# A change to a kernel

A Trainium2 kernel in Tile for eight cores. Each change is traced through the code before it is run; then its result is given, and at the end why.

## The inputs

From the reference program:

~~~python
D_MODEL = 1024
BATCH = 1
SEQ = 256
DEPTH = 1
CHUNK = 64
SB_BLOCK = 128
SB_HEADS = 8
SB_HEAD_DIM = 64
SB_WIDTH = SB_HEADS * SB_HEAD_DIM
RET_HEADS = 8
RET_QK_DIM = 64
RET_V_DIM = 128
RET_QK_WIDTH = RET_HEADS * RET_QK_DIM
RET_V_WIDTH = RET_HEADS * RET_V_DIM
IN_COLS = 3 * SB_WIDTH + 2 * RET_QK_WIDTH + 2 * RET_V_WIDTH
N_BRANCHES = 2
ROPE_BASE = 10000.0
N_GROUPS = 4
EXPERTS_PER_GROUP = 4
N_EXPERTS = N_GROUPS * EXPERTS_PER_GROUP
TOP_K_IN_GROUP = 2
D_FF_EXPERT = 512
EPS = 1e-6
kernel_name = "hybrid_stickbreak_retention_hmoe"
_drawn_inputs = setup_float32
def setup_float32(seed: int = 0) -> dict:
    key = jax.random.key(0)
    ks = jax.random.split(key, 20)
    f32 = jnp.float32
    def w(k, shape, fan_in):
        return jax.random.normal(k, shape, f32) * (fan_in ** -0.5)
    def gain(k, shape):
        return 1.0 + 0.02 * jax.random.normal(k, shape, f32)
    L = DEPTH
    return {
        "x": jax.random.normal(ks[0], (BATCH, SEQ, D_MODEL), f32),
        "norm_mix_g": gain(ks[1], (L, D_MODEL)),
        "w_in": w(ks[2], (L, D_MODEL, IN_COLS), D_MODEL),
        "w_gate": w(ks[3], (L, D_MODEL, N_BRANCHES * D_MODEL), D_MODEL),
        "b_gate": 0.02 * jax.random.normal(ks[4], (L, N_BRANCHES * D_MODEL), f32),
        "w_sb_out": w(ks[5], (L, SB_WIDTH, D_MODEL), SB_WIDTH),
        "w_ret_out": w(ks[6], (L, RET_V_WIDTH, D_MODEL), RET_V_WIDTH),
        "ret_norm_g": gain(ks[7], (L, RET_V_WIDTH)),
        "w_out": w(ks[8], (L, D_MODEL, D_MODEL), D_MODEL),
        "norm_ffn_g": gain(ks[9], (L, D_MODEL)),
        "w_group_router": w(ks[10], (L, D_MODEL, N_GROUPS), D_MODEL),
        "b_group_router": 0.01 * jax.random.normal(ks[11], (L, N_GROUPS), f32),
        "w_expert_router": w(ks[12], (L, D_MODEL, N_EXPERTS), D_MODEL),
        "b_expert_router": 0.01 * jax.random.normal(ks[13], (L, N_EXPERTS), f32),
        "w_exp_gate": w(ks[14], (L, N_EXPERTS, D_MODEL, D_FF_EXPERT), D_MODEL),
        "w_exp_up": w(ks[15], (L, N_EXPERTS, D_MODEL, D_FF_EXPERT), D_MODEL),
        "w_exp_down": w(ks[16], (L, N_EXPERTS, D_FF_EXPERT, D_MODEL), D_FF_EXPERT),
        "norm_final_g": gain(ks[17], (D_MODEL,)),
    }
def setup_float32(seed=0):
    import zlib
    import numpy as np
    out = dict(_drawn_inputs(seed))
    spreads = {}
    factors = {'b_gate': 4.699,
     'ret_norm_g': 22.508,
     'b_group_router': 32.787,
     'b_expert_router': 28.134,
     'norm_final_g': 8.255,
     'norm_ffn_g': 7.38}
    for name, (base, spread) in spreads.items():
        noise = np.random.default_rng([zlib.crc32(name.encode()), seed]).standard_normal(out[name].shape)
        drawn = base * np.exp(spread * noise) if base else spread * noise
        out[name] = __import__('jax').numpy.asarray(drawn.astype(out[name].dtype))
    for name, factor in factors.items():
        out[name] = (out[name] * factor).astype(out[name].dtype)
    return out
def setup_inputs():
    return {k: jnp.asarray(v).astype(jnp.bfloat16) for k, v in setup_float32(0).items()}
~~~

## The kernel

This version passes the check below. Lines that stand in the diff are not repeated here, as marked.

~~~python
import ml_dtypes
import numpy as np
import concourse.bass as bass
from concourse import mybir
F32 = mybir.dt.float32
F32R = mybir.dt.float32r
BF16 = mybir.dt.bfloat16
ALU = mybir.AluOpType
ACTF = mybir.ActivationFunctionType
AX = mybir.AxisListType
GROUPS = [list(range(8))]
EPS = 1e-6
ALL8 = ("core_a", "core_b", "hbm")
LNEXP = "natural_log_exp_and_others"
def input_shard_spec():
    return {
        "w_sb_out": (None, None, ALL8),
        "w_ret_out": (None, None, ALL8),
        "w_exp_gate": (None, "hbm", None, ("core_a", "core_b")),
        "w_exp_up": (None, "hbm", None, ("core_a", "core_b")),
        "w_exp_down": (None, "hbm", ("core_a", "core_b"), None),
    }
def _pack(f, dt):
    fo, cols, off = {}, [], 0
    for k, v in f.items():
        fo[k] = (off, off + v.shape[1])
        off += v.shape[1]
        cols.append(v)
    return np.ascontiguousarray(np.concatenate(cols, 1).astype(dt)), fo
def _tables():
    half = 32
    inv = 10000.0 ** (-np.arange(half, dtype=np.float32) / half)
    ang = np.arange(256, dtype=np.float32)[None, :] * inv[:, None].astype(np.float32)
    cos, sin = np.cos(ang), np.sin(ang)
    c64 = np.concatenate([cos, cos], 0)
    s64 = np.concatenate([sin, sin], 0)
    f = {"cos": np.concatenate([c64, c64 * 0.125], 0), "sin": np.concatenate([s64, s64 * 0.125], 0)}
    ftab, fo = _pack(f, np.float32)
    s = np.arange(256)[:, None]
    t = np.arange(256)[None, :]
    dist = np.where(s // 64 <= t // 64, np.abs(t - s), 1e9)
    swap = np.zeros((128, 128))
    for d in range(128):
        swap[d, (d + 64) % 128] = 1.0
    i = np.arange(128)
    b = {
        "nmask": np.where(i[:, None] < i[None, :], 0.0, -1e30),
        "ntri": np.where(i[:, None] >= i[None, :], -1.0, 0.0),
        "swap": swap,
        "dist": np.concatenate([dist[:128, :], dist[128:, 128:]], 1),
    }
    btab, bo = _pack(b, ml_dtypes.bfloat16)
    ident = np.ascontiguousarray(np.eye(128).astype(ml_dtypes.bfloat16))
    lg = np.log(1.0 - 2.0 ** (-5.0 - np.arange(8, dtype=np.float64))).astype(np.float32)
    lgt = np.ascontiguousarray(np.repeat(lg[:, None], 128, 1))
    sel = np.zeros((8, 16, 8, 128), np.float32)
    for c in range(8):
        for i in range(8):
            sel[c, (c % 2) * 8 + i, i, :] = 1.0
    sel = np.ascontiguousarray(sel.reshape(128, 1024).astype(ml_dtypes.bfloat16))
    return ftab, fo, btab, bo, ident, lgt, sel
def kernel(tc, ins, outs):
    nc = tc.nc
    PSUM = bass.MemoryType.PSUM
    ftab, fo, btab, bo, idt, lgt, selt = _tables()
    fdram = nc.inline_tensor(ftab, "ftab")
    bdram = nc.inline_tensor(btab, "btab")
# ... lines 68 to 118 stand in the diff
        nc.gpsimd.dma_start(gfin[:], ins["norm_final_g"].rearrange("(p j) -> p j", j=8))
        wrb = sb.tile([128, 8, 20], BF16, name="wrb")
        nc.gpsimd.dma_start(wrb[:, :, 0:4], ins["w_group_router"][0].rearrange("(p j) c -> p j c", j=8))
        nc.gpsimd.dma_start(wrb[:, :, 4:20], ins["w_expert_router"][0].rearrange("(p j) c -> p j c", j=8))
        rbb = sb.tile([32, 20], BF16, name="rbb")
        nc.gpsimd.dma_start(rbb[:, 0:4], ins["b_group_router"][0:1, :].partition_broadcast(32))
# ... lines 125 to 305 stand in the diff
            nc.vector.tensor_scalar(out=gt[:, s, :], in0=gt[:, s, :], scalar1=bgf[:, s:s + 1], scalar2=-80.0, op0=ALU.add, op1=ALU.max)
# ... lines 307 to 314 stand in the diff
            nc.tensor.transpose(xop[:, j, :], xov[:, j, :], identb[0:32, 0:32])
        xoT = sb.tile([128, 8, 32], F32, name="xoT")
        nc.scalar.copy(xoT[:], xop[:])
        wrf = sb.tile([128, 8, 20], F32, name="wrf")
# ... lines 319 to 338 stand in the diff
        nc.vector.tensor_copy(msend[:, :, 0, :], mixv)
        nc.vector.tensor_tensor(out=msend[:, :, 1, :], in0=mixv, in1=msend[:, :, 0, :], op=ALU.subtract)
        mall = sb.tile([128, 8, 64], BF16, name="mall")
# ... lines 342 to 348 stand in the diff
                nc.tensor.matmul(hp[:, c].rearrange("p v t -> p (v t)"), wof[:, r, :].rearrange("p (k j) -> p j k", j=8)[:, c, :], mall[:, r, :], start=r == 0, stop=r == 7)
        h = sb.tile([128, 8, 32], F32, name="h")
        hf_ = h[:].rearrange("p c t -> p (c t)")
        nc.vector.tensor_tensor(out=h[:], in0=hp[:, :, 0, :], in1=xoT[:], op=ALU.add)
        nc.vector.tensor_tensor(out=h[:], in0=h[:], in1=hp[:, :, 1, :], op=ALU.add)
        hsq = sb.tile([128, 8, 32], F32R, name="hsq")
        nc.scalar.activation(hsq[:], h[:], ACTF.Square)
        ssp = bank(5, [128, 32], name="ssp")
        for c in range(8):
            nc.tensor.matmul(ssp[:], onesm[:], hsq[:, c, :], start=c == 0, stop=c == 7)
        hrst = sb.tile([128, 32], F32, name="hrst")
        nc.scalar.activation(hrst[:], ssp[:], ACTF.Ln, scale=1.0, bias=epst[:])
        nc.scalar.activation(hrst[:], hrst[:], ACTF.Exp, scale=-0.5)
        hg = sb.tile([128, 8, 32], F32, name="hg")
        nc.vector.tensor_tensor(out=hg[:], in0=h[:], in1=gffnf[:].unsqueeze(2).to_broadcast([128, 8, 32]), op=ALU.mult)
        hn = sb.tile([128, 8, 32], F32, name="hn")
        nc.vector.tensor_tensor(out=hn[:], in0=hg[:], in1=hrst[:].unsqueeze(1).to_broadcast([128, 8, 32]), op=ALU.mult)
        hsnd = sb.tile([128, 9, 32], BF16, name="hsnd")
        nc.gpsimd.memset(hsnd[:, 8, :], 0.0)
        nc.scalar.copy(hsnd[:, 0:8, :], hn[:])
        lgp = bank(6, [32, 20], name="lgp")
        for c in range(8):
            nc.tensor.matmul(lgp[:], hn[:, c, :], wrf[:, c, :], start=c == 0, stop=c == 7)
        lo = sb.tile([32, 20], F32, name="lo")
        nc.vector.tensor_tensor(out=lo[:], in0=lgp[:], in1=rbb[:], op=ALU.add)
        gm = sb.tile([32, 1], F32, name="gm")
        nc.vector.tensor_reduce(out=gm[:], in_=lo[:, 0:4], axis=AX.X, op=ALU.max)
        ngm = sb.tile([32, 1], F32, name="ngm")
        nc.vector.tensor_scalar(out=ngm[:], in0=gm[:], scalar1=-1.0, scalar2=None, op0=ALU.mult)
        ge = sb.tile([32, 4], F32, name="ge")
        gs = sb.tile([32, 1], F32, name="gs")
        nc.scalar.activation(ge[:], lo[:, 0:4], ACTF.Exp, bias=ngm[:], accum_out=gs[:])
        goff = sb.tile([32, 4], F32, name="goff")
        nc.vector.tensor_scalar(out=goff[:], in0=lo[:, 0:4], scalar1=gm[:], scalar2=-1e30, op0=ALU.is_lt, op1=ALU.mult)
        msk = sb.tile([32, 4, 4], F32, name="msk")
        nc.vector.tensor_tensor(out=msk[:], in0=lo[:, 4:20].rearrange("p (g e) -> p g e", g=4), in1=goff[:].unsqueeze(2).to_broadcast([32, 4, 4]), op=ALU.add)
        mskf = msk[:].rearrange("p g e -> p (g e)")
        top = sb.tile([32, 8], F32, name="top")
        nc.vector.max(top[:], mskf)
        nv1 = sb.tile([32, 1], F32, name="nv1")
        nc.vector.tensor_scalar(out=nv1[:], in0=top[:, 0:1], scalar1=-1.0, scalar2=None, op0=ALU.mult)
        ee = sb.tile([32, 16], F32, name="ee")
        nc.scalar.activation(ee[:], mskf, ACTF.Exp, bias=nv1[:])
        cmb = sb.tile([32, 16], F32, name="cmb")
        s2 = sb.tile([32, 1], F32, name="s2")
        nc.vector.scalar_tensor_tensor(out=cmb[:], in0=mskf, scalar=top[:, 1:2], in1=ee[:], op0=ALU.is_ge, op1=ALU.mult, accum_out=s2[:])
        den = sb.tile([32, 1], F32, name="den")
        nc.vector.tensor_tensor(out=den[:], in0=s2[:], in1=gs[:], op=ALU.mult)
        nc.vector.reciprocal(den[:], den[:])
        nc.vector.tensor_scalar(out=cmb[:], in0=cmb[:], scalar1=den[:], scalar2=None, op0=ALU.mult)
        cTp = bank(7, [16, 32], name="cTp")
        nc.tensor.transpose(cTp[:], cmb[:], idf[:])
        nc.vector.tensor_copy(hsnd[0:16, 8, :], cTp[:])
        nc.scalar.preload_act_table_set("silu_and_others")
        hall = sb.tile([128, 8, 288], BF16, name="hall", tag="xh")
# ... lines 404 to 410 stand in the diff
        for pr in range(8):
            cbp = bank(6 + pr % 2, [128, 256], name="cbp")
            nc.tensor.matmul(cbp[:], sel[:, pr, :], cT, start=True, stop=True)
            nc.scalar.copy(cb[:, pr, :], cbp[:])
        hid = []
        for pr in range(9):
            if pr < 8:
                gu = bank(4 + pr % 2, [128, 2, 256], name="gu")
                for u, wt_ in enumerate((wg, wu)):
                    for c in range(8):
                        nc.tensor.matmul(gu[:, u, :], wt_[:, pr, c, :], hall[:, :, c * 32:(c + 1) * 32], start=c == 0, stop=c == 7)
                sl = sb.tile([128, 256], F32, name="sl", tag="sl", bufs=2)
                nc.scalar.activation(sl[:], gu[:, 0, :], ACTF.Silu)
                pu = sb.tile([128, 256], F32, name="pu", tag="pu", bufs=2)
                nc.vector.tensor_tensor(out=pu[:], in0=gu[:, 1, :], in1=sl[:], op=ALU.mult)
                hd = sb.tile([128, 256], BF16, name="hd", tag="hd", bufs=3)
                nc.vector.tensor_tensor(out=hd[:], in0=pu[:], in1=cb[:, pr, :], op=ALU.mult)
                hid.append(hd)
            if pr > 0:
                q = pr - 1
                wdv = wd[:, q, :].rearrange("p (k j) -> p j k", j=8)
                for c in range(8):
                    nc.tensor.matmul(yT[c // 2][:, c % 2].rearrange("p s t -> p (s t)"), wdv[:, c, :], hid[q][:], start=(q == 0 and c % 2 == 0), stop=q == 7, skip_group_check=True)
        ysend = sb.tile([128, 8, 8, 32], BF16, name="ysend")
        for b in range(4):
            dst = ysend[:, :, 2 * b:2 * b + 2, :].rearrange("p s c t -> p c s t")
            if b % 2:
                nc.scalar.copy(dst, yT[b][:])
            else:
                nc.vector.tensor_copy(dst, yT[b][:])
        nc.scalar.preload_act_table_set(LNEXP)
        yred = sb.tile([128, 256], BF16, name="yred")
        with tc.collective(replica_groups=GROUPS, shared_outs=[yred[:]], shared_ins=[ysend[:]], sems=1) as cc:
            (recv,) = cc.sems
            inc = cc.remote_dma_broadcast_einops(yred[:], ysend[:].rearrange("p s c t -> p s (c t)"), remote_sem=recv, reduce="R p S f -> S p f", op=ALU.add)
            cc.wait_inc(recv, inc, acquire=[yred[:]], acquire_for_writing=[ysend[:]])
        o = sb.tile([128, 8, 32], F32, name="o")
        of_ = o[:].rearrange("p c t -> p (c t)")
        nc.vector.tensor_tensor(out=of_, in0=hf_, in1=yred[:], op=ALU.add)
        osq = sb.tile([128, 8, 32], F32R, name="osq")
        nc.scalar.activation(osq[:], o[:], ACTF.Square)
        osp = bank(4, [128, 32], name="osp")
        for c in range(8):
            nc.tensor.matmul(osp[:], onesm[:], osq[:, c, :], start=c == 0, stop=c == 7)
        orst = sb.tile([128, 32], F32, name="orst")
        nc.scalar.activation(orst[:], osp[:], ACTF.Ln, scale=1.0, bias=epst[:])
        nc.scalar.activation(orst[:], orst[:], ACTF.Exp, scale=-0.5)
        og = sb.tile([128, 8, 32], F32, name="og")
        nc.vector.tensor_tensor(out=og[:], in0=o[:], in1=gfin[:].unsqueeze(2).to_broadcast([128, 8, 32]), op=ALU.mult)
        ob = sb.tile([128, 8, 32], BF16, name="ob")
        nc.vector.tensor_tensor(out=ob[:], in0=og[:], in1=orst[:].unsqueeze(1).to_broadcast([128, 8, 32]), op=ALU.mult)
        otp = bank(5, [32, 8, 128], BF16, name="otp")
        for c in range(8):
            nc.tensor.transpose(otp[:, c, :], ob[:, c, :], identb)
        fo_ = sb.tile([32, 1024], BF16, name="fo_")
        nc.vector.tensor_copy(fo_[:].rearrange("t (k j) -> t j k", j=8), otp[:])
        fall = sb.tile([32, 8, 1024], BF16, name="fall", tag="big")
        with tc.collective(replica_groups=GROUPS, shared_outs=[fall[:]], sems=1) as cc:
            (recv,) = cc.sems
            inc = cc.remote_dma_broadcast_einops(fall[:], fo_[:], remote_sem=recv, repeat="R p f -> S p R f")
            cc.wait_inc(recv, inc, acquire=[fall[:]])
        nc.sync.dma_start(outs[0][0].rearrange("(r t) n -> t r n", t=32), fall[:])
~~~

## The check

Each version is built for the chip and then run in the instruction-level simulator with its race detector on. The run must end, and the outputs must be finite and agree with the reference within bounds. A version can fail by a data race, a semaphore race, a deadlock, NaN or inf, wrong values, a read of memory that it has not written, or a refusal by the build. The simulator fills memory that was never written with NaN and refuses most reads of bytes that still belong to an earlier tile. Tile gives a tile its slot at its first write; tiles of one tag take their slots in the order in which the code first writes them, while other ready work may be reordered; a deadlock over slots is found when the kernel is built.

## Change 1, to the kernel above

~~~diff
--- before.py
+++ after.py
@@ -68,51 +68,248 @@
     idram = nc.inline_tensor(idt, "idt")
     sdram = nc.inline_tensor(selt, "seltab")
     ldram = nc.inline_tensor(lgt, "lgt")
-    with tc.tile_pool(name="sb", bufs=1) as sb, tc.tile_pool(name="ps", bufs=1, space=PSUM) as ps:
+    ACT, DVE, PE, SP = (mybir.EngineType.Activation, mybir.EngineType.DVE, mybir.EngineType.PE, mybir.EngineType.SP)
+    with tc.tile_pool(name="sb", bufs=1) as sb, tc.tile_pool(name="ps", bufs=1, space=PSUM) as ps, tc.manual_schedule(engines={ACT, DVE, PE, SP}):
         def bank(i, shape, dt=F32, name=None):
             return ps.tile(shape, dt, tag=f"b{i}", name=name)
         x = sb.tile([128, 2, 1024], BF16, name="x", tag="xh")
-        for t in range(2):
-            nc.sync.dma_start(x[:, t, :], ins["x"][0, t * 128:(t + 1) * 128, :])
+        nc.sync.dma_start(x[:, 0, :], ins["x"][0, 0:128, :])
         identt = sb.tile([128, 128], BF16, name="identt")
         nc.scalar.dma_start(identt[:], idram[:, :])
+        nc.sync.dma_start(x[:, 1, :], ins["x"][0, 128:256, :])
         identb = identt[:]
         nc.scalar.preload_act_table_set(LNEXP)
         gmix = sb.tile([128, 8], BF16, name="gmix")
-        nc.gpsimd.dma_start(gmix[:], ins["norm_mix_g"][0].rearrange("(p j) -> p j", j=8))
+        nc.scalar.dma_start(gmix[:], ins["norm_mix_g"][0].rearrange("(p j) -> p j", j=8))
         spid = nc.sync.partition_id()
         w = sb.tile([128, 8, 832], BF16, name="w")
         win = ins["w_in"][0].rearrange("(p j) c -> p j c", j=8)
         wga = ins["w_gate"][0].rearrange("(p j) c -> p j c", j=8)
-        for i in range(2):
-            nc.sync.dma_start(w[:, :, 64 * i:64 + 64 * i], win[:, :, bass.ds(spid * 64 + 1536 + 512 * i, 64)])
-        for i in range(3):
-            nc.sync.dma_start(w[:, :, 128 + 64 * i:192 + 64 * i], win[:, :, bass.ds(spid * 64 + 512 * i, 64)])
-        for i in range(2):
-            nc.sync.dma_start(w[:, :, 320 + 128 * i:448 + 128 * i], win[:, :, bass.ds(spid * 128 + 2560 + 1024 * i, 128)])
+        def ld(dst, n, src, off):
+            nc.sync.dma_start(w[:, :, dst:dst + n], src[:, :, bass.ds(spid * n + off, n)])
+        ld(0, 64, win, 1536)
+        ld(64, 64, win, 2048)
         ft = sb.tile([128, ftab.shape[1]], F32, name="ft")
-        nc.scalar.dma_start(ft[:], fdram[:, :])
+        ld(128, 64, win, 0)
+        ld(192, 64, win, 512)
+        nc.sync.dma_start(ft[:], fdram[:, :])
         bt = sb.tile([128, btab.shape[1]], BF16, name="bt")
-        nc.gpsimd.dma_start(bt[:], bdram[:, :])
-        gpid = nc.gpsimd.partition_id()
-        lg = sb.tile([128, 1], F32, name="lg")
-        nc.gpsimd.dma_start(lg[:], ldram[bass.ds(gpid, 1), :].rearrange("a p -> p a"))
-        xo = sb.tile([32, 1024], BF16, name="xo")
-        nc.gpsimd.dma_start(xo[:], ins["x"][0, bass.ds(gpid * 32, 32), :])
-        gro = sb.tile([128, 1], BF16, name="gro")
-        nc.gpsimd.dma_start(gro[:], ins["ret_norm_g"][0, bass.ds(gpid * 128, 128)].rearrange("(p a) -> p a", a=1))
-        bg = sb.tile([128, 2], BF16, name="bg")
-        for sec in range(2):
-            nc.gpsimd.dma_start(bg[:, sec:sec + 1], ins["b_gate"][0, bass.ds(gpid * 128 + sec * 1024, 128)].rearrange("(p a) -> p a", a=1))
-        for i in range(2):
-            nc.sync.dma_start(w[:, :, 576 + 128 * i:704 + 128 * i], wga[:, :, bass.ds(spid * 128 + 1024 * i, 128)])
+        nc.sync.dma_start(bt[:], bdram[:, :])
+        ld(448, 128, win, 3584)
+        ld(256, 64, win, 1024)
+        ld(320, 128, win, 2560)
+        ld(576, 128, wga, 0)
+        ld(704, 128, wga, 1024)
         wrt = sb.tile([128, 8, 128], BF16, name="wrt")
         nc.sync.dma_start(wrt[:], ins["w_ret_out"][0].rearrange("(h d) c -> d h c", d=128))
         wsb = sb.tile([128, 8, 128], BF16, name="wsb")
         for q in range(2):
             nc.sync.dma_start(wsb[q * 64:q * 64 + 64], ins["w_sb_out"][0].rearrange("(h d) c -> d h c", d=64))
         wof = sb.tile([128, 8, 1024], BF16, name="wof")
-        nc.sync.dma_start(wof[:], ins["w_out"][0].rearrange("(r p) c -> p r c", p=128))
+        wosrc = ins["w_out"][0].rearrange("(r p) c -> p r c", p=128)
+        wg = sb.tile([128, 8, 8, 128], BF16, name="wg")
+        wu = sb.tile([128, 8, 8, 128], BF16, name="wu")
+        wd = sb.tile([128, 8, 1024], BF16, name="wd")
+        def ld_out(q):
+            nc.sync.dma_start(wof[:, 2 * q:2 * q + 2], wosrc[:, 2 * q:2 * q + 2])
+        def ld_exp(u):
+            q, k = divmod(u, 3)
+            es = slice(q * 2, q * 2 + 2)
+            if k == 0:
+                nc.sync.dma_start(wg[:, es], ins["w_exp_gate"][0, es].rearrange("e (p j) f -> p e j f", j=8))
+            elif k == 1:
+                nc.sync.dma_start(wu[:, es], ins["w_exp_up"][0, es].rearrange("e (p j) f -> p e j f", j=8))
+            else:
+                nc.sync.dma_start(wd[:, es], ins["w_exp_down"][0, es].rearrange("e f n -> f e n"))
+        def gate(ap):
+            tc.keep_in_program_order(nc.gpsimd.memset(ap, 0.0))
+        ones = sb.tile([128, 128], F32, name="ones")
+        nc.gpsimd.memset(ones[:], 1.0)
+        onesr = sb.tile([128, 128], F32R, name="onesr")
+        nc.gpsimd.tensor_copy(onesr[:], ones[:])
+        epst = sb.tile([128, 1], F32, name="epst")
+        nc.vector.memset(epst[:], EPS)
+        warm = sb.tile([128, 256], BF16, name="warm")
+        nc.vector.memset(warm[:], 0.0)
+        nones = sb.tile([128, 128], BF16, name="nones")
+        nc.vector.memset(nones[:], -1.0)
+        gpid = nc.gpsimd.partition_id()
+        lg = sb.tile([128, 1], F32, name="lg")
+        nc.gpsimd.dma_start(lg[:], ldram[bass.ds(gpid, 1), :].rearrange("a p -> p a"))
+        gro = sb.tile([128, 1], BF16, name="gro")
+        nc.gpsimd.dma_start(gro[:], ins["ret_norm_g"][0, bass.ds(gpid * 128, 128)].rearrange("(p a) -> p a", a=1))
+        onesm = sb.tile([128, 128], F32R, name="onesm")
+        onesv = sb.tile([128, 128], F32R, name="onesv")
+        nc.vector.tensor_scalar(out=onesv[:], in0=ones[:], scalar1=1.0 / 128, scalar2=None, op0=ALU.mult)
+        nc.vector.tensor_scalar(out=onesm[:], in0=ones[:], scalar1=1.0 / 1024, scalar2=None, op0=ALU.mult)
+        fr = lambda k: ft[:, fo[k][0]:fo[k][1]]
+        br = lambda k: bt[:, bo[k][0]:bo[k][1]]
+        wup = bank(7, [128, 256], name="wup")
+        for i in range(14):
+            nc.tensor.matmul(wup[:], warm[:, 0:128], warm[:], start=True, stop=True)
+        sqs = sb.tile([128, 1024], BF16, name="sqs")
+        ss = sb.tile([128, 2], F32, name="ss")
+        gmixf = sb.tile([128, 8], F32, name="gmixf")
+        nc.vector.tensor_copy(gmixf[:], gmix[:])
+        xT = sb.tile([128, 8, 256], F32R, name="xT")
+        xv = x[:].rearrange("p t (k j) -> p t j k", j=8)
+        xp = [bank(q, [128, 2, 256], BF16, name=f"xp{q}") for q in range(4)]
+        for t in range(2):
+            for j in range(8):
+                nc.tensor.transpose(xp[j // 2][:, j % 2, t * 128:(t + 1) * 128], xv[:, t, j, :], identb)
+        nc.scalar.activation(sqs[:], x[:, 0, :], ACTF.Square, accum_out=ss[:, 0:1])
+        for q in range(3):
+            nc.vector.tensor_tensor(out=xT[:, 2 * q:2 * q + 2, :], in0=xp[q][:], in1=gmixf[:, 2 * q:2 * q + 2].unsqueeze(2).to_broadcast([128, 2, 256]), op=ALU.mult)
+        for j in range(2):
+            nc.scalar.activation(xT[:, 6 + j, :], xp[3][:, j, :], ACTF.Copy, scale=gmixf[:, 6 + j:7 + j])
+        nc.scalar.activation(sqs[:], x[:, 1, :], ACTF.Square, accum_out=ss[:, 1:2])
+        rstd = sb.tile([128, 2], F32, name="rstd")
+        rstd2 = sb.tile([128, 2], F32, name="rstd2")
+        wr = sb.tile([128, 8, 960], F32R, name="wr", tag="big")
+        wsrc = w[:, :, 0:128].rearrange("p j (s h d) -> p j s h d", s=2, h=2)
+        wdst = wr[:, :, 832:960].rearrange("p j (s h d) -> p j s h d", s=2, h=2)
+        for s in range(2):
+            nc.vector.tensor_copy(wr[:, :, s * 64:s * 64 + 64], w[:, :, s * 64:s * 64 + 64])
+        for s in range(2):
+            nc.gpsimd.tensor_copy(wdst[:, :, s, 1, :], wsrc[:, :, s, 0, :])
+            nc.scalar.activation(wdst[:, :, s, 0, :], wsrc[:, :, s, 1, :], ACTF.Copy, scale=-1.0)
+        swapr = sb.tile([128, 128], F32R, name="swapr")
+        nc.gpsimd.tensor_copy(swapr[:], br("swap"))
+        nc.scalar.activation(rstd[:], ss[:], ACTF.Ln, scale=1.0 / 1024, bias=epst[:])
+        nc.scalar.activation(rstd2[:], rstd[:], ACTF.Exp, scale=-1.0)
+        nc.scalar.activation(rstd[:], rstd[:], ACTF.Exp, scale=-0.5)
+        diag = sb.tile([128, 2, 128], F32R, name="diag")
+        for t in range(2):
+            nc.vector.tensor_scalar(out=diag[:, t, :], in0=identb, scalar1=rstd[:, t:t + 1], scalar2=None, op0=ALU.mult)
+        nc.scalar.activation(wr[:, :, 128:192], w[:, :, 128:192], ACTF.Copy, scale=0.125)
+        nc.vector.tensor_copy(wr[:, :, 192:256], w[:, :, 192:256])
+        def feat(out, lo, n):
+            for j in range(8):
+                nc.tensor.matmul(out, wr[:, j, lo:lo + n], xT[:, j, :], start=j == 0, stop=j == 7)
+        qkp = bank(4, [128, 256], name="qkp")
+        qrp = bank(6, [128, 256], name="qrp")
+        feat(qkp[:], 0, 128)
+        feat(qrp[:], 832, 128)
+        rbp = bank(5, [128, 256], name="rbp")
+        nc.tensor.matmul(rbp[:], onesr[:], diag[:].rearrange("p t n -> p (t n)"), start=True, stop=True)
+        rb = sb.tile([128, 256], F32, name="rb")
+        nc.scalar.copy(rb[:], rbp[:])
+        dec = sb.tile([128, 384], F32, name="dec")
+        nc.scalar.activation(dec[:], br("dist"), ACTF.Exp, scale=lg[:])
+        t1 = sb.tile([128, 256], F32, name="t1")
+        nc.vector.tensor_tensor(out=t1[:], in0=qkp[:], in1=fr("cos"), op=ALU.mult)
+        t2 = sb.tile([128, 256], F32, name="t2")
+        nc.vector.tensor_tensor(out=t2[:], in0=qrp[:], in1=fr("sin"), op=ALU.mult)
+        qkr = sb.tile([128, 256], F32R, name="qkr")
+        nc.vector.tensor_tensor(out=qkr[:], in0=t1[:], in1=t2[:], op=ALU.add)
+        decr = sb.tile([128, 384], F32, name="decr")
+        nc.gpsimd.tensor_tensor(out=decr[:, 0:256], in0=dec[:, 0:256], in1=rb[:], op=ALU.mult)
+        nc.gpsimd.tensor_tensor(out=decr[:, 256:384], in0=dec[:, 256:384], in1=rb[:, 128:256], op=ALU.mult)
+        skp = bank(0, [64, 2, 256], name="skp")
+        feat(skp[:, 0, :], 128, 64)
+        feat(skp[:, 1, :], 192, 64)
+        swp = bank(1, [128, 256], name="swp")
+        nc.tensor.matmul(swp[:], swapr[:], qkr[:], start=True, stop=True)
+        krs = sb.tile([64, 256], F32R, name="krs")
+        nc.scalar.copy(krs[:], swp[0:64, :])
+        nc.vector.tensor_copy(wr[:, :, 448:512], w[:, :, 448:512])
+        nc.scalar.copy(wr[:, :, 512:576], w[:, :, 512:576])
+        sk = sb.tile([64, 2, 256], BF16, name="sk")
+        nc.vector.tensor_tensor(out=sk[:], in0=skp[:], in1=rb[0:64, :].unsqueeze(1).to_broadcast([64, 2, 256]), op=ALU.mult)
+        rgp = bank(3, [128, 256], name="rgp")
+        feat(rgp[:], 448, 128)
+        scp = bank(4, [128, 384], name="scp")
+        nc.tensor.matmul(scp[:, 0:256], krs[:, 0:128], qkr[0:64, :], start=True, stop=True)
+        nc.tensor.matmul(scp[:, 256:384], krs[:, 128:256], qkr[0:64, 128:256], start=True, stop=True)
+        zp = bank(2, [128, 384], name="zp")
+        nc.tensor.matmul(zp[:, 0:256], sk[:, 1, 0:128], sk[:, 0, :], start=True, stop=False, skip_group_check=True)
+        nc.tensor.matmul(zp[:, 256:384], sk[:, 1, 128:256], sk[:, 0, 128:256], start=False, stop=False, skip_group_check=True)
+        nc.tensor.matmul(zp[:, 0:128], identb, br("nmask"), start=False, stop=False, skip_group_check=True)
+        nc.tensor.matmul(zp[:, 256:384], identb, br("nmask"), start=False, stop=True, skip_group_check=True)
+        nc.vector.tensor_copy(wr[:, :, 256:320], w[:, :, 256:320])
+        nc.vector.tensor_copy(wr[:, :, 320:448], w[:, :, 320:448])
+        rgs = sb.tile([128, 256], F32, name="rgs")
+        nc.vector.tensor_tensor(out=rgs[:], in0=rgp[:], in1=rb[:], op=ALU.mult)
+        rgc = sb.tile([128, 256], F32, name="rgc")
+        nc.vector.tensor_scalar(out=rgc[:], in0=rgs[:], scalar1=-80.0, scalar2=None, op0=ALU.max)
+        sT = sb.tile([128, 384], F32R, name="sT")
+        nc.vector.tensor_tensor(out=sT[:], in0=scp[:], in1=decr[:], op=ALU.mult)
+        za = sb.tile([128, 384], F32, name="za")
+        nc.scalar.activation(za[:], zp[:], ACTF.Abs)
+        nc.scalar.activation(za[:], za[:], ACTF.Exp, scale=-1.0)
+        nc.scalar.activation(za[:], za[:], ACTF.Ln, bias=1.0)
+        tkp = bank(7, [128, 2, 256], name="tkp")
+        for t in range(2):
+            for j in range(8):
+                nc.tensor.matmul(tkp[:, t, :], xT[:, j, t * 128:(t + 1) * 128], wr[:, j, 192:448], start=j == 0, stop=j == 7)
+        nc.scalar.activation(rgc[:], rgc[:], ACTF.Exp, scale=-1.0)
+        nc.scalar.activation(rgc[:], rgc[:], ACTF.Ln, bias=1.0)
+        spt = sb.tile([128, 384], BF16, name="spt")
+        nc.vector.scalar_tensor_tensor(out=spt[:], in0=zp[:], scalar=0.0, in1=za[:], op0=ALU.max, op1=ALU.add)
+        nc.scalar.activation(rgc[:], rgc[:], ACTF.Exp, scale=-1.0)
+        vr = sb.tile([128, 2, 128], F32R, name="vr")
+        vs = sb.tile([128, 2, 64], BF16, name="vs")
+        grof = sb.tile([128, 1], F32, name="grof")
+        nc.gpsimd.tensor_copy(grof[:], gro[:])
+        sil = sb.tile([128, 256], F32, name="sil")
+        nc.scalar.activation(vr[:, 0, :], tkp[:, 0, 128:256], ACTF.Copy, scale=rstd2[:, 0:1])
+        nc.vector.tensor_scalar(out=vr[:, 1, :], in0=tkp[:, 1, 128:256], scalar1=rstd2[:, 1:2], scalar2=None, op0=ALU.mult)
+        nc.vector.scalar_tensor_tensor(out=sil[:], in0=rgs[:], scalar=grof[:], in1=rgc[:], op0=ALU.mult, op1=ALU.mult)
+        for t in range(2):
+            nc.vector.tensor_scalar(out=vs[:, t, :], in0=tkp[:, t, 64:128], scalar1=rstd[:, t:t + 1], scalar2=None, op0=ALU.mult)
+        nc.tensor.matmul(zp[:, :], br("ntri"), spt[:], start=False, stop=False, skip_group_check=True)
+        nc.tensor.matmul(zp[:, 128:256], nones[:], spt[:, 256:384], start=False, stop=True, skip_group_check=True)
+        yp = bank(5, [128, 256], name="yp")
+        nc.tensor.matmul(yp[:], vr[:, 0, :], sT[:, 0:256], start=True, stop=False, skip_group_check=True)
+        nc.tensor.matmul(yp[:, 128:256], vr[:, 1, :], sT[:, 256:384], start=False, stop=True, skip_group_check=True)
+        wt = sb.tile([128, 384], BF16, name="wt")
+        ysq = sb.tile([128, 256], F32R, name="ysq")
+        nc.scalar.activation(ysq[:], yp[:], ACTF.Square)
+        nc.scalar.activation(wt[:], zp[:], ACTF.Exp)
+        yu = sb.tile([128, 256], F32, name="yu")
+        nc.vector.tensor_tensor(out=yu[:], in0=yp[:], in1=sil[:], op=ALU.mult)
+        msp = bank(6, [128, 256], name="msp")
+        nc.tensor.matmul(msp[:], onesv[:], ysq[:], start=True, stop=True)
+        ysc = sb.tile([128, 256], F32, name="ysc")
+        nc.scalar.activation(ysc[:], msp[:], ACTF.Ln, bias=epst[:])
+        nc.scalar.activation(ysc[:], ysc[:], ACTF.Exp, scale=-0.5)
+        ysp = bank(0, [128, 128], name="ysp")
+        ysp2 = bank(1, [128, 128], name="ysp2")
+        nc.tensor.matmul(ysp[0:64, :], vs[:, 0, :], wt[:, 0:128], start=True, stop=True)
+        nc.tensor.matmul(ysp2[64:128, :], vs[:, 0, :], wt[:, 128:256], start=True, stop=False)
+        nc.tensor.matmul(ysp2[64:128, :], vs[:, 1, :], wt[:, 256:384], start=False, stop=True)
+        yssend = sb.tile([128, 128], BF16, name="yssend")
+        nc.vector.tensor_copy(yssend[0:64, :], ysp[0:64, :])
+        nc.vector.tensor_copy(yssend[64:128, :], ysp2[64:128, :])
+        yrsend = sb.tile([128, 256], F32R, name="yrsend")
+        nc.vector.tensor_tensor(out=yrsend[:], in0=yu[:], in1=ysc[:], op=ALU.mult)
+        ysall = sb.tile([128, 8, 128], BF16, name="ysall")
+        yrall = sb.tile([128, 8, 256], F32R, name="yrall")
+        ld_out(0)
+        with tc.collective(replica_groups=GROUPS, shared_outs=[ysall[:], yrall[:]], sems=2) as cc:
+            r1, r2 = cc.sems
+            i1 = cc.remote_dma_broadcast_einops(ysall[:], yssend[:], remote_sem=r1, repeat="R p f -> S p R f")
+            i2 = cc.remote_dma_broadcast_einops(yrall[:], yrsend[:], remote_sem=r2, repeat="R p f -> S p R f")
+            gate(wof[0:1, 2, 0:2])
+            cc.wait_inc(r1, i1, acquire=[ysall[:]])
+            cc.wait_inc(r2, i2, acquire=[yrall[:]])
+        for q in range(1, 4):
+            ld_out(q)
+        ld_exp(0)
+        nc.vector.tensor_copy(wr[:, :, 576:704], w[:, :, 576:704])
+        nc.scalar.copy(wr[:, :, 704:832], w[:, :, 704:832])
+        gp = bank(3, [128, 2, 256], name="gp")
+        for s in range(2):
+            feat(gp[:, s, :], 576 + s * 128, 128)
+        gt = sb.tile([128, 2, 256], F32, name="gt")
+        wrtr = sb.tile([128, 8, 128], F32R, name="wrtr")
+        nc.vector.tensor_copy(wrtr[:], wrt[:])
+        nc.vector.tensor_tensor(out=gt[:], in0=gp[:], in1=rb[:].unsqueeze(1).to_broadcast([128, 2, 256]), op=ALU.mult)
+        bg = sb.tile([128, 2], BF16, name="bg")
+        for sec in range(2):
+            nc.gpsimd.dma_start(bg[:, sec:sec + 1], ins["b_gate"][0, bass.ds(gpid * 128 + sec * 1024, 128)].rearrange("(p a) -> p a", a=1))
+        xo = sb.tile([32, 1024], BF16, name="xo")
+        nc.gpsimd.dma_start(xo[:], ins["x"][0, bass.ds(gpid * 32, 32), :])
         gffn = sb.tile([128, 8], BF16, name="gffn")
         nc.gpsimd.dma_start(gffn[:], ins["norm_ffn_g"][0].rearrange("(p j) -> p j", j=8))
         gfin = sb.tile([128, 8], BF16, name="gfin")
@@ -125,181 +322,6 @@
         nc.gpsimd.dma_start(rbb[:, 4:20], ins["b_expert_router"][0:1, :].partition_broadcast(32))
         sel = sb.tile([16, 8, 128], BF16, name="sel")
         nc.gpsimd.dma_start(sel[:].rearrange("p r k -> p (r k)"), sdram[bass.ds(gpid * 16, 16), :])
-        wg = sb.tile([128, 8, 8, 128], BF16, name="wg")
-        wu = sb.tile([128, 8, 8, 128], BF16, name="wu")
-        wd = sb.tile([128, 8, 1024], BF16, name="wd")
-        for q in range(4):
-            es = slice(q * 2, q * 2 + 2)
-            nc.sync.dma_start(wg[:, es], ins["w_exp_gate"][0, es].rearrange("e (p j) f -> p e j f", j=8))
-            nc.sync.dma_start(wu[:, es], ins["w_exp_up"][0, es].rearrange("e (p j) f -> p e j f", j=8))
-            nc.sync.dma_start(wd[:, es], ins["w_exp_down"][0, es].rearrange("e f n -> f e n"))
-        fr = lambda k: ft[:, fo[k][0]:fo[k][1]]
-        br = lambda k: bt[:, bo[k][0]:bo[k][1]]
-        ones = sb.tile([128, 128], F32, name="ones")
-        nc.gpsimd.memset(ones[:], 1.0)
-        onesr = sb.tile([128, 128], F32R, name="onesr")
-        nc.gpsimd.tensor_copy(onesr[:], ones[:])
-        onesm = sb.tile([128, 128], F32R, name="onesm")
-        nc.gpsimd.tensor_scalar(out=onesm[:], in0=ones[:], scalar1=1.0 / 1024, scalar2=None, op0=ALU.mult)
-        onesv = sb.tile([128, 128], F32R, name="onesv")
-        nc.gpsimd.tensor_scalar(out=onesv[:], in0=ones[:], scalar1=1.0 / 128, scalar2=None, op0=ALU.mult)
-        nones = sb.tile([128, 128], BF16, name="nones")
-        nc.gpsimd.memset(nones[:], -1.0)
-        swapr = sb.tile([128, 128], F32R, name="swapr")
-        nc.gpsimd.tensor_copy(swapr[:], br("swap"))
-        idf = sb.tile([32, 32], F32, name="idf")
-        nc.gpsimd.tensor_copy(idf[:], identt[0:32, 0:32])
-        epst = sb.tile([128, 1], F32, name="epst")
-        nc.gpsimd.memset(epst[:], EPS)
-        sqs = sb.tile([128, 1024], BF16, name="sqs")
-        ss = sb.tile([128, 2], F32, name="ss")
-        for t in range(2):
-            nc.scalar.activation(sqs[:], x[:, t, :], ACTF.Square, accum_out=ss[:, t:t + 1])
-        rstd = sb.tile([128, 2], F32, name="rstd")
-        nc.scalar.activation(rstd[:], ss[:], ACTF.Ln, scale=1.0 / 1024, bias=epst[:])
-        rstd2 = sb.tile([128, 2], F32, name="rstd2")
-        nc.scalar.activation(rstd2[:], rstd[:], ACTF.Exp, scale=-1.0)
-        nc.scalar.activation(rstd[:], rstd[:], ACTF.Exp, scale=-0.5)
-        gmixf = sb.tile([128, 8], F32, name="gmixf")
-        nc.vector.tensor_copy(gmixf[:], gmix[:])
-        xT = sb.tile([128, 8, 256], F32R, name="xT")
-        xv = x[:].rearrange("p t (k j) -> p t j k", j=8)
-        for q in range(4):
-            xp = bank(q, [128, 2, 256], BF16, name="xp")
-            for j in range(2):
-                for t in range(2):
-                    nc.tensor.transpose(xp[:, j, t * 128:(t + 1) * 128], xv[:, t, q * 2 + j, :], identb)
-            if q < 3:
-                nc.vector.tensor_tensor(out=xT[:, 2 * q:2 * q + 2, :], in0=xp[:], in1=gmixf[:, 2 * q:2 * q + 2].unsqueeze(2).to_broadcast([128, 2, 256]), op=ALU.mult)
-            else:
-                for j in range(2):
-                    nc.scalar.activation(xT[:, 6 + j, :], xp[:, j, :], ACTF.Copy, scale=gmixf[:, 6 + j:7 + j])
-        diag = sb.tile([128, 2, 128], F32R, name="diag")
-        wr = sb.tile([128, 8, 960], F32R, name="wr", tag="big")
-        nc.vector.tensor_copy(wr[:, :, 0:128], w[:, :, 0:128])
-        wsrc = w[:, :, 0:128].rearrange("p j (s h d) -> p j s h d", s=2, h=2)
-        wdst = wr[:, :, 832:960].rearrange("p j (s h d) -> p j s h d", s=2, h=2)
-        for s in range(2):
-            nc.scalar.activation(wdst[:, :, s, 0, :], wsrc[:, :, s, 1, :], ACTF.Copy, scale=-1.0)
-            nc.vector.tensor_copy(wdst[:, :, s, 1, :], wsrc[:, :, s, 0, :])
-        nc.scalar.activation(wr[:, :, 128:192], w[:, :, 128:192], ACTF.Copy, scale=0.125)
-        nc.vector.tensor_copy(wr[:, :, 192:256], w[:, :, 192:256])
-        nc.vector.tensor_copy(wr[:, :, 256:320], w[:, :, 256:320])
-        for t in range(2):
-            nc.vector.tensor_scalar(out=diag[:, t, :], in0=identb, scalar1=rstd[:, t:t + 1], scalar2=None, op0=ALU.mult)
-        nc.vector.tensor_copy(wr[:, :, 320:448], w[:, :, 320:448])
-        nc.scalar.copy(wr[:, :, 448:576], w[:, :, 448:576])
-        def feat(out, lo, n):
-            for j in range(8):
-                nc.tensor.matmul(out, wr[:, j, lo:lo + n], xT[:, j, :], start=j == 0, stop=j == 7)
-        qkp = bank(4, [128, 2, 256], name="qkp")
-        feat(qkp[:, 0, :], 0, 128)
-        feat(qkp[:, 1, :], 832, 128)
-        rbp = bank(5, [128, 256], name="rbp")
-        nc.tensor.matmul(rbp[:], onesr[:], diag[:].rearrange("p t n -> p (t n)"), start=True, stop=True)
-        rb = sb.tile([128, 256], F32, name="rb")
-        nc.scalar.copy(rb[:], rbp[:])
-        dec = sb.tile([128, 384], F32, name="dec")
-        nc.scalar.activation(dec[:], br("dist"), ACTF.Exp, scale=lg[:])
-        t1 = sb.tile([128, 256], F32, name="t1")
-        nc.vector.tensor_tensor(out=t1[:], in0=qkp[:, 0, :], in1=fr("cos"), op=ALU.mult)
-        t2 = sb.tile([128, 256], F32, name="t2")
-        nc.vector.tensor_tensor(out=t2[:], in0=qkp[:, 1, :], in1=fr("sin"), op=ALU.mult)
-        qkr = sb.tile([128, 256], F32R, name="qkr")
-        nc.vector.tensor_tensor(out=qkr[:], in0=t1[:], in1=t2[:], op=ALU.add)
-        decr = sb.tile([128, 384], F32, name="decr")
-        nc.gpsimd.tensor_tensor(out=decr[:, 0:256], in0=dec[:, 0:256], in1=rb[:], op=ALU.mult)
-        nc.gpsimd.tensor_tensor(out=decr[:, 256:384], in0=dec[:, 256:384], in1=rb[:, 128:256], op=ALU.mult)
-        skp = bank(6, [64, 2, 256], name="skp")
-        feat(skp[:, 0, :], 128, 64)
-        feat(skp[:, 1, :], 192, 64)
-        sk = sb.tile([64, 2, 256], BF16, name="sk")
-        nc.vector.tensor_tensor(out=sk[:], in0=skp[:], in1=rb[0:64, :].unsqueeze(1).to_broadcast([64, 2, 256]), op=ALU.mult)
-        swp = bank(0, [128, 256], name="swp")
-        nc.tensor.matmul(swp[:], swapr[:], qkr[:], start=True, stop=True)
-        krs = sb.tile([64, 256], F32R, name="krs")
-        nc.scalar.copy(krs[:], swp[0:64, :])
-        tkp = bank(7, [128, 2, 256], name="tkp")
-        for t in range(2):
-            for j in range(8):
-                nc.tensor.matmul(tkp[:, t, :], xT[:, j, t * 128:(t + 1) * 128], wr[:, j, 256:512], start=j == 0, stop=j == 7)
-        vr = sb.tile([128, 2, 128], F32R, name="vr")
-        vs = sb.tile([128, 2, 64], BF16, name="vs")
-        scp = bank(1, [128, 384], name="scp")
-        nc.tensor.matmul(scp[:, 0:256], krs[:, 0:128], qkr[0:64, :], start=True, stop=True)
-        nc.tensor.matmul(scp[:, 256:384], krs[:, 128:256], qkr[0:64, 128:256], start=True, stop=True)
-        sT = sb.tile([128, 384], F32R, name="sT")
-        nc.vector.tensor_tensor(out=sT[:], in0=scp[:], in1=decr[:], op=ALU.mult)
-        for t in range(2):
-            nc.scalar.activation(vr[:, t, :], tkp[:, t, 64:192], ACTF.Copy, scale=rstd2[:, t:t + 1])
-            nc.vector.tensor_scalar(out=vs[:, t, :], in0=tkp[:, t, 0:64], scalar1=rstd[:, t:t + 1], scalar2=None, op0=ALU.mult)
-        zp = bank(2, [128, 384], name="zp")
-        nc.tensor.matmul(zp[:, 0:256], sk[:, 1, 0:128], sk[:, 0, :], start=True, stop=False, skip_group_check=True)
-        nc.tensor.matmul(zp[:, 256:384], sk[:, 1, 128:256], sk[:, 0, 128:256], start=False, stop=False, skip_group_check=True)
-        nc.tensor.matmul(zp[:, 0:128], identb, br("nmask"), start=False, stop=False, skip_group_check=True)
-        nc.tensor.matmul(zp[:, 256:384], identb, br("nmask"), start=False, stop=True, skip_group_check=True)
-        za = sb.tile([128, 384], F32, name="za")
-        nc.scalar.activation(za[:], zp[:], ACTF.Abs)
-        nc.scalar.activation(za[:], za[:], ACTF.Exp, scale=-1.0)
-        nc.scalar.activation(za[:], za[:], ACTF.Ln, bias=1.0)
-        spt = sb.tile([128, 384], BF16, name="spt")
-        nc.vector.scalar_tensor_tensor(out=spt[:], in0=zp[:], scalar=0.0, in1=za[:], op0=ALU.max, op1=ALU.add)
-        rgp = bank(3, [128, 256], name="rgp")
-        feat(rgp[:], 448, 128)
-        rgs = sb.tile([128, 256], F32, name="rgs")
-        nc.vector.tensor_tensor(out=rgs[:], in0=rgp[:], in1=rb[:], op=ALU.mult)
-        rgc = sb.tile([128, 256], F32, name="rgc")
-        nc.vector.tensor_scalar(out=rgc[:], in0=rgs[:], scalar1=-80.0, scalar2=None, op0=ALU.max)
-        nc.scalar.activation(rgc[:], rgc[:], ACTF.Exp, scale=-1.0)
-        nc.scalar.activation(rgc[:], rgc[:], ACTF.Ln, bias=1.0)
-        nc.scalar.activation(rgc[:], rgc[:], ACTF.Exp, scale=-1.0)
-        grof = sb.tile([128, 1], F32, name="grof")
-        nc.gpsimd.tensor_copy(grof[:], gro[:])
-        sil = sb.tile([128, 256], F32, name="sil")
-        nc.vector.scalar_tensor_tensor(out=sil[:], in0=rgs[:], scalar=grof[:], in1=rgc[:], op0=ALU.mult, op1=ALU.mult)
-        yp = bank(5, [128, 256], name="yp")
-        nc.tensor.matmul(yp[:], vr[:, 0, :], sT[:, 0:256], start=True, stop=False, skip_group_check=True)
-        nc.tensor.matmul(yp[:, 128:256], vr[:, 1, :], sT[:, 256:384], start=False, stop=True, skip_group_check=True)
-        ysq = sb.tile([128, 256], F32R, name="ysq")
-        nc.scalar.activation(ysq[:], yp[:], ACTF.Square)
-        msp = bank(0, [128, 256], name="msp")
-        nc.tensor.matmul(msp[:], onesv[:], ysq[:], start=True, stop=True)
-        ysc = sb.tile([128, 256], F32, name="ysc")
-        nc.scalar.activation(ysc[:], msp[:], ACTF.Ln, bias=epst[:])
-        nc.scalar.activation(ysc[:], ysc[:], ACTF.Exp, scale=-0.5)
-        yu = sb.tile([128, 256], F32, name="yu")
-        nc.vector.tensor_tensor(out=yu[:], in0=yp[:], in1=sil[:], op=ALU.mult)
-        yrsend = sb.tile([128, 256], F32R, name="yrsend")
-        nc.vector.tensor_tensor(out=yrsend[:], in0=yu[:], in1=ysc[:], op=ALU.mult)
-        yrall = sb.tile([128, 8, 256], F32R, name="yrall")
-        with tc.collective(replica_groups=GROUPS, shared_outs=[yrall[:]], sems=1) as cc:
-            (recv,) = cc.sems
-            inc = cc.remote_dma_broadcast_einops(yrall[:], yrsend[:], remote_sem=recv, repeat="R p f -> S p R f")
-            cc.wait_inc(recv, inc, acquire=[yrall[:]])
-        nc.tensor.matmul(zp[:, :], br("ntri"), spt[:], start=False, stop=False, skip_group_check=True)
-        nc.tensor.matmul(zp[:, 128:256], nones[:], spt[:, 256:384], start=False, stop=True, skip_group_check=True)
-        wt = sb.tile([128, 384], BF16, name="wt")
-        nc.scalar.activation(wt[:], zp[:], ACTF.Exp)
-        ysp = bank(1, [128, 128], name="ysp")
-        ysp2 = bank(4, [128, 128], name="ysp2")
-        nc.tensor.matmul(ysp[0:64, :], vs[:, 0, :], wt[:, 0:128], start=True, stop=True)
-        nc.tensor.matmul(ysp2[64:128, :], vs[:, 0, :], wt[:, 128:256], start=True, stop=False)
-        nc.tensor.matmul(ysp2[64:128, :], vs[:, 1, :], wt[:, 256:384], start=False, stop=True)
-        yssend = sb.tile([128, 128], BF16, name="yssend")
-        nc.vector.tensor_copy(yssend[0:64, :], ysp[0:64, :])
-        nc.scalar.copy(yssend[64:128, :], ysp2[64:128, :])
-        ysall = sb.tile([128, 8, 128], BF16, name="ysall")
-        with tc.collective(replica_groups=GROUPS, shared_outs=[ysall[:]], sems=1) as cc:
-            (recv,) = cc.sems
-            inc = cc.remote_dma_broadcast_einops(ysall[:], yssend[:], remote_sem=recv, repeat="R p f -> S p R f")
-            cc.wait_inc(recv, inc, acquire=[ysall[:]])
-        nc.vector.tensor_copy(wr[:, :, 576:704], w[:, :, 576:704])
-        nc.scalar.copy(wr[:, :, 704:832], w[:, :, 704:832])
-        gp = bank(6, [128, 2, 256], name="gp")
-        for s in range(2):
-            feat(gp[:, s, :], 576 + s * 128, 128)
-        gt = sb.tile([128, 2, 256], F32, name="gt")
-        nc.vector.tensor_tensor(out=gt[:], in0=gp[:], in1=rb[:].unsqueeze(1).to_broadcast([128, 2, 256]), op=ALU.mult)
         bgf = sb.tile([128, 2], F32, name="bgf")
         nc.gpsimd.tensor_copy(bgf[:], bg[:])
         for s in range(2):
@@ -307,8 +329,8 @@
         nc.scalar.activation(gt[:], gt[:], ACTF.Exp, scale=-1.0)
         nc.scalar.activation(gt[:], gt[:], ACTF.Ln, bias=1.0)
         nc.scalar.activation(gt[:], gt[:], ACTF.Exp, scale=-1.0)
-        wrtr = sb.tile([128, 8, 128], F32R, name="wrtr")
-        nc.vector.tensor_copy(wrtr[:], wrt[:])
+        idf = sb.tile([32, 32], F32, name="idf")
+        nc.gpsimd.tensor_copy(idf[:], identt[0:32, 0:32])
         xop = bank(7, [128, 8, 32], BF16, name="xop")
         xov = xo[:].rearrange("t (k j) -> t j k", j=8)
         for j in range(8):
@@ -319,20 +341,20 @@
         nc.gpsimd.tensor_copy(wrf[:], wrb[:])
         gffnf = sb.tile([128, 8], F32, name="gffnf")
         nc.gpsimd.tensor_copy(gffnf[:], gffn[:])
-        rtp = bank(3, [128, 256], name="rtp")
-        for r in range(8):
-            nc.tensor.matmul(rtp[:], wrtr[:, r, :], yrall[:, r, :], start=r == 0, stop=r == 7)
         sbp = [bank(2 - q, [128, 128], name=f"sbp{q}") for q in range(2)]
         for r in range(8):
             for q in range(2):
                 nc.tensor.matmul(sbp[q][:], wsb[q * 64:q * 64 + 64, r, :], ysall[q * 64:q * 64 + 64, r, :], start=r == 0, stop=r == 7)
+        rtp = bank(6, [128, 256], name="rtp")
+        for r in range(8):
+            nc.tensor.matmul(rtp[:], wrtr[:, r, :], yrall[:, r, :], start=r == 0, stop=r == 7)
         m1 = sb.tile([128, 256], F32, name="m1")
         m2 = sb.tile([128, 256], F32, name="m2")
         mix = sb.tile([128, 256], F32, name="mix")
-        nc.vector.tensor_tensor(out=m2[:], in0=rtp[:], in1=gt[:, 1, :], op=ALU.mult)
         for q in range(2):
             qs = slice(q * 128, q * 128 + 128)
             nc.vector.tensor_tensor(out=m1[:, qs], in0=sbp[q][:], in1=gt[:, 0, qs], op=ALU.mult)
+        nc.vector.tensor_tensor(out=m2[:], in0=rtp[:], in1=gt[:, 1, :], op=ALU.mult)
         nc.vector.tensor_tensor(out=mix[:], in0=m1[:], in1=m2[:], op=ALU.add)
         mixv = mix[:].rearrange("p (s t) -> p s t", t=32)
         msend = sb.tile([128, 8, 2, 32], BF16, name="msend")
@@ -342,7 +364,10 @@
         with tc.collective(replica_groups=GROUPS, shared_outs=[mall[:]], shared_ins=[msend[:]], sems=1) as cc:
             (recv,) = cc.sems
             inc = cc.remote_dma_broadcast_einops(mall[:], msend[:].rearrange("p s v t -> p s (v t)"), remote_sem=recv, rearrange="R P S F -> S P R F")
+            gate(wu[0:1, 0, 0, 0:2])
             cc.wait_inc(recv, inc, acquire=[mall[:]], acquire_for_writing=[msend[:]])
+        for u in range(1, 6):
+            ld_exp(u)
         hp = bank(4, [128, 8, 2, 32], name="hp")
         for c in range(8):
             for r in range(8):
@@ -404,7 +429,10 @@
         with tc.collective(replica_groups=GROUPS, shared_outs=[hall[:]], sems=1) as cc:
             (recv,) = cc.sems
             inc = cc.remote_dma_broadcast_einops(hall[:], hsnd[:].rearrange("p c t -> p (c t)"), remote_sem=recv, repeat="R p f -> S p R f")
+            gate(wg[0:1, 4, 0, 0:2])
             cc.wait_inc(recv, inc, acquire=[hall[:]])
+        for u in range(6, 12):
+            ld_exp(u)
         cb = sb.tile([128, 8, 256], BF16, name="cb")
         cT = hall[0:16, :, 256:288]
         yT = [bank(b, [128, 2, 8, 32], name=f"yT{b}") for b in range(4)]
~~~

### Trace

1. Hunks in order.
 - Pool line: adds `tc.manual_schedule(engines={ACT, DVE, PE, SP})`. Loads go mostly to sync in a new order through `ld`; `wof` and the experts load through `ld_out` and `ld_exp`; `gate` memsets appear.
 - Compute before the collectives is rewritten: new tile `warm`, new `wup` in b7. Banks now: xp0–3 b0–b3, qkp b4, qrp b6, rbp b5, skp b0, swp b1, rgp b3, scp b4, zp b2, tkp b7, yp b5, msp b6, ysp b0, ysp2 b1, gp b3. tkp reads `wr` columns 192:448.
 - Two collectives become one with `sems=2`.
 - Old blocks removed; `idf` moved; rtp to b6, after sbp.
 - Gates and expert loads follow the mall and hall sends.

2. Columns of `w`. `ld(dst, n, src, off)` reads `spid * n + off`. Old pairs were 0←1536, 64←2048, 128←0, 192←512, 256←1024 (n 64), 320←2560, 448←3584 (n 128), gates 576←0 and 704←1024. All nine recur with the same n. `wr` is then filled: 0:128 in two 64-wide copies, 832:960 by GpSimd and ACT halves, 128:192, 192:256, 448:512, 512:576, 256:320, 320:448, then 576:832. No column is read unfilled.

3. Do the tkp slices still name the right columns? `wr[:, j, 192:448]` puts the stick-breaking v (256:320) at 64:128 and the retention v (320:448) at 128:256. The code reads `tkp[:, t, 64:128]` into `vs` and 128:256 into `vr`. Columns 0:64 are a spare product, never read. Size is 2·256·4 = 2048 bytes, one bank. The second t's `start` clears bits only after the first t's group has ended.

4. Gates. u=0 loads wg 0:2; u=1 wu 0:2; u=5 wd 2:4; u=6 wg 4:6; u=11 wd 6:8. All twelve (q,k) pairs are loaded. `gate(wof[0:1, 2, 0:2])` lies in rows 2:4, overwritten by `ld_out(1)`; `gate(wu[0:1, 0, 0, 0:2])` by `ld_exp(1)`; `gate(wg[0:1, 4, 0, 0:2])` by `ld_exp(6)`. Each zero is written first and replaced by a load that Tile orders after it (same tile, overlapping bytes). None of the zeros survives.

5. Could a gate hang the sync queue? The first gate needs only GpSimd to pass the two sends, which need yssend and yrsend. Those depend on w, ft, bt, the GpSimd loads of lg and gro, and compute, all issued on sync before `ld_out(0)` or on other queues. The second gate follows the mall send: it needs wsb, wrt (early loads), gt, bg. The third follows the hall send: hp needs all of `wof`, released by the first gate; the router weights come through GpSimd. No load behind a gate feeds the send in front of it.

6. With program order on four engines, do slots form a cycle?
 - DVE runs gmixf, xT, wr, diag, wr192, t1, t2, qkr, wr448, sk, wr256, wr320, rgs, rgc, sT, spt, vr1, sil, vs, yu, yssend, yrsend.
 - PE runs wup, transposes, qkp, qrp, rbp, skp, swp, rgp, scp, zp, tkp, zp again, yp, msp, ysp, ysp2.
 - skp takes b0 after the xT read of xp0; swp b1 after xp1; rgp b3 after ACT's xp3 copies; scp b4 after t1; zp b2 after xp2.
 - tkp waits for wr256 and wr320, which stand before rgs on DVE and need no PE work after rgp. yp b5 waits for ACT's `rb` copy; msp b6 for t2; ysp b0 for sk; ysp2 b1 for krs.
 - ACT runs za, then the rgc chain, then vr0; rgc's DVE input precedes spt, so ACT and DVE do not cross. ysq and wt follow yp and the second zp pair, which precede msp on PE.
 - Later: gp b3 after rgs, xop b7 after vs, sbp0 b2 after wt, sbp1 b1 after yssend, rtp b6 after the first ysc, hp b4 after sT.
 Every wait points backwards in program order.

7. zp accumulation. Its first matmul has `start=True`; columns 256:384 are then overwritten through clear bits, and nmask adds. The Trainium skill's PSUM page says a matmul without `first_mm` adds where the bit is set; no other tile uses b2 until sbp0, so ntri and nones add onto the logits. The Abs and max reads are ordered ahead by the tile's dependencies.

8. First writers. `warm` is set by DVE before wup; wup is never read and needs no reader. `ones` comes from GpSimd before onesv and onesm. `identt`, `gmix` and `bt` are loaded before their readers. `idf` now precedes cTp. GpSimd's new work (wdst copies, gates) touches SBUF only; decr reads `rb`, not PSUM. DVE's vr1 has one PSUM tensor plus a per-partition scalar, which is legal.

9. One collective with two receivers: each send has its own `remote_sem`, r1 or r2, and its own `wait_inc` amount, so neither wait can be met by the other's increments. Outputs ysall and yrall have private tags.

10. Space: only `warm` adds, 512 bytes per partition. Is the total near the limit? Padding each tag to 32 bytes and taking bt as 768·2 = 1536 (dist has 384 columns):
 - through identt, gmix, w, ft, bt, wrt, wsb, wof and experts: 91424
 - constants, sqs, ss, gmixf, xT, rstd pair, big (30720): 135424
 - swapr through sk: 146176; rgs through yrsend: 159520; ysall, yrall, gt, wrtr: 175904
 - GpSimd-loaded small tiles, bgf, idf: 180640; xoT through mall: 187456; h through den: 192832
 - cb, sl, pu, hd, ysend, yred: 207168; o through fo_: 212928.
 The SBUF page gives 224 − 16 KiB, about 208 KiB = 212992. It fits by 64 bytes: very tight, yet within the stated figure. That "about" leaves a residual risk.

11. PSUM holds eight tags of at most 2048 bytes each, so all eight banks suffice.

12. Weighing: no fault was met in columns, slots, order or semaphores. The riskiest new accesses are the gate memsets into weight tiles, closed by `ld_out(1)`, `ld_exp(1)` and `ld_exp(6)` rewriting those bytes. The thinnest margin is the 64 bytes of SBUF. The expectation is a pass, with a refusal for space the likeliest alternative.

Verdict before the run: it passes the check (chance of passing: 80 in 100).

### Result

The version was refused by the build.

~~~text
ValueError: Not enough space for pool "sb" with 207.9375 kb per partition, max_allocated=0 in MemoryType.SB. There was 207.8740234375 kb per partition left
Pool allocated at kernel.py:83
~~~

## Trying a fix

Step 10 counted the pool correctly but set it against too large a limit. The first figure of the message, 207.9375 kb, is the step's 212928 bytes. The second, 207.8740234375 kb, is 212863 bytes, not 212992, so the pool is 65 bytes too large instead of 64 bytes inside. The line of the change that sets this off is `warm = sb.tile([128, 256], BF16, name="warm")`, the only added SBUF tile: 256 times 2 gives 512 bytes, and 212416 fitted before. The repair has to free at least 65 bytes and keep the warm-up matmuls. `warm` is last read by the `wup` matmuls, long before `wt` is first written, and `wt` needs 768 bytes. One tag for both removes all 512 bytes, and no early tile has to wait.

~~~diff
--- before.py
+++ after.py
@@ -130,5 +130,5 @@
         epst = sb.tile([128, 1], F32, name="epst")
         nc.vector.memset(epst[:], EPS)
-        warm = sb.tile([128, 256], BF16, name="warm")
+        warm = sb.tile([128, 256], BF16, name="warm", tag="wt")
         nc.vector.memset(warm[:], 0.0)
         nones = sb.tile([128, 128], BF16, name="nones")
@@ -263,5 +263,5 @@
         nc.tensor.matmul(yp[:], vr[:, 0, :], sT[:, 0:256], start=True, stop=False, skip_group_check=True)
         nc.tensor.matmul(yp[:, 128:256], vr[:, 1, :], sT[:, 256:384], start=False, stop=True, skip_group_check=True)
-        wt = sb.tile([128, 384], BF16, name="wt")
+        wt = sb.tile([128, 384], BF16, name="wt", tag="wt")
         ysq = sb.tile([128, 256], F32R, name="ysq")
         nc.scalar.activation(ysq[:], yp[:], ACTF.Square)
~~~

The total falls to 212416 bytes, 447 below the reported room. The new slot wait is that the `Exp` into `wt` follows the `wup` matmuls; it already depends on later PE work on `zp`, so it points backwards and closes no cycle. What remains is a second fault hidden by the refusal, in the gates, the manual order or the merged collective; the trace found none there, so a pass is likely. Chance of passing: 86 in 100.

The patched version passed the check.

The pass confirms that the pool fits and that the added slot order builds; the patched version was not run on a chip. The patch cures the shortage and keeps all fourteen warm-up matmuls. It gives up only the separate slots of `warm` and `wt`: the `Exp` into `wt` has to follow the `wup` matmuls, which its later reads of `zp` already made it do. A `warm` of 128 columns, with `wup` narrowed to match, would free 256 bytes and should also do.

## Why change 1 failed

The rule that decides is that the summed slots of a pool must fit the space the builder has left, and the message itself states that space. With `bufs=1` an untagged name keeps its own slot for the whole kernel, and tiles of one tag share a slot.

Before the change the pool had no `warm`, and the remaining 447 bytes of slack let it fit, assuming the same limit there; the message gives the limit for this version only.

On a chip. The build refuses this version, so no program exists and nothing reaches a chip.

The trace in hindsight. Step 10 went wrong at its end. Its claim that only `warm` adds space holds. The error is "It fits by 64 bytes": it took "about 208 KiB" as exactly 212992 bytes. The Trainium skill's SBUF page gives ≈208 KiB after the DMA-descriptor scratch, a figure it marks as approximate. The builder had 129 bytes less.

What takes those 129 bytes is not printed. Still, so thin a margin against an approximate figure could not support a pass. Step 12 named the refusal as the likeliest alternative, yet ranked it below a pass; the weight belonged on the refusal.

Nothing in the message contradicts the other steps. The patched version keeps the columns, gates and receivers that they checked, and it passed.

To carry over. When a change adds an SBUF tile to a nearly full pool, add up every slot in bytes and do not take a small remainder under the approximate 208 KiB as a fit. Here any remainder under 129 bytes meant a refusal.
